# A change to a kernel

A Trainium2 kernel in raw Bass. Each change is traced through the code before it is run; then its result is given, and at the end why.

## The inputs

From the reference program:

~~~python
D_MODEL = 1024
BATCH = 1
SEQ = 128
DEPTH = 2
DEC_BATCH = 1
DEC_SEQ = 256
PAST_LEN = 128
GRID_W = 64
N_HEADS = 8
N_KV_HEADS = 4
HEAD_DIM = 64
KV_GROUP = N_HEADS // N_KV_HEADS
ROPE_THETA = 10000.0
Q_BLOCK = 128
ATTN_Q_W = N_HEADS * HEAD_DIM
ATTN_KV_W = N_KV_HEADS * HEAD_DIM
GMLP_GROUPS = 4
GMLP_CHUNK = 128
GMLP_GROUP_W = 128
GMLP_W = GMLP_GROUPS * GMLP_GROUP_W
DN_HEADS = 4
DN_DK = 128
DN_DV = 128
DN_W = DN_HEADS * DN_DV
DN_CHUNK = 64
CONV_K = 5
N_DIR = 2
N_BRANCH = 3
BRANCH_W = 512
IN_SIZES = (ATTN_Q_W, ATTN_KV_W, ATTN_KV_W, GMLP_W, GMLP_W, 3 * DN_W, N_DIR * DN_HEADS, N_DIR * DN_HEADS, DN_W, N_BRANCH * D_MODEL)
IN_W = sum(IN_SIZES)
FFN_DIM = 2816
N_EXPERTS = 8
TOP_K = 2
EXPERT_DIM = 1408
N_MOD = 6
EPS = 1e-6
kernel_name = 'hybrid_diffusion_prefix_trunk_step'
~~~

The reference program's inputs, by name, type and shape:

~~~text
x_prompt: float32 [1, 128, 1024]
x_sample: float32 [1, 256, 1024]
cache_attn_k: float32 [1, 2, 128, 4, 64]
cache_attn_v: float32 [1, 2, 128, 4, 64]
state_delta: float32 [1, 2, 2, 4, 128, 128]
c: float32 [1, 1024]
c_ctx: float32 [1024]
ada_w: float32 [2, 1024, 6144]
ada_b: float32 [2, 6144]
norms: float32 [2, 4, 1024]
w_in: float32 [2, 1024, 7184]
qk_norm: float32 [2, 2, 64]
gmlp_norm: float32 [2, 512]
gmlp_ws: float32 [2, 4, 128, 128]
gmlp_bs: float32 [2, 4, 128]
dn_conv: float32 [2, 5, 1536]
dn_a_log: float32 [2, 2, 4]
dn_dt_bias: float32 [2, 2, 4]
dn_norm: float32 [2, 128]
w_branch: float32 [2, 3, 512, 1024]
w_out: float32 [2, 1024, 1024]
ffn_w_gate: float32 [1, 1024, 2816]
ffn_w_up: float32 [1, 1024, 2816]
ffn_w_down: float32 [1, 2816, 1024]
moe_router: float32 [1, 1024, 8]
moe_w_gate: float32 [1, 8, 1024, 1408]
moe_w_up: float32 [1, 8, 1024, 1408]
moe_w_down: float32 [1, 8, 1408, 1024]
~~~

## The kernel

This version passes the check below. Parts that the changes do not touch are left out, as marked.

~~~python
import math
from contextlib import ExitStack
import numpy as np
import concourse.bass as bass
from concourse import mybir
F32 = mybir.dt.float32
F32R = mybir.dt.float32r
BF16 = mybir.dt.bfloat16
U32 = mybir.dt.uint32
I32 = mybir.dt.int32
ALU = mybir.AluOpType
ACT = mybir.ActivationFunctionType
AX = mybir.AxisListType
P = 128
D = 1024
KT = D // P
DEPTH = 2
CTX, LAT = 128, 256
TOK = CTX + LAT
NT = TOK // P
# ... lines 21 to 26 left out
NE, ED = 8, 1408
EPS = 1e-6
TOP_K, SLOTS = 2, P
NI = 1 + (TOP_K * TOK + (NE - 1) * (SLOTS - 1)) // SLOTS + 1
MIN_ITEMS = TOP_K * TOK // SLOTS
FG, FE = FFN // P, ED // P
C_QA, C_KA, C_U, C_V, C_DN, C_BA, C_Z, C_GATE = 0, 512, 1024, 1536, 2048, 3584, 3600, 4112
NSLOT = 4
SLOT = 4096
CROW = CTX + LAT + 4 * (CONV_K // 2)
# ... lines 37 to 44 stand in the diff
        + [spot for s in range(1, LAST + 1) for spot in ((f"w{s}", 2), (f"u{s}", 4 if s < LAST else 3))]
        + [("uw", 3), ("ws0", 3), ("so0", 4), ("ws1", 3)])
MASKED = -30000.0
ADA_FIRST = (0, 1, 2, 3)
ADA_AT = (dict(p=(4, 5, 6), d0=(7,), d1=(), oc=(8, 9), wo=(10, 11), nb=(12, 13), n4=(14, 15)),
# ... lines 50 to 54 left out
PER = dict(proj_mm=N_PROJ, proj_ev=N_PROJ, x_rt=6, x_dg=6, xt_p=16, h_a=8, h_d=8, h_hi=16, h_v=16,
           y_mm=6, y_rt=6, xk=6, gr_mm=8, gr_ev=8,
           pads=1, conv=12, silu=3, dsq=1, dst=9, droot=1, qkn=9, kvt_mm=6, kvt_ev=6,
           ba_v=1, ba_l=1, g_ok=1, gc_mm=1, gc_v=1, gc_e=1, beg=1,
# ... lines 59 to 69 left out
def constants():
# ... lines 71 to 76 left out
    for t in range(LAT // P):
# ... lines 78 to 105 left out
def build(nc, cst_d, x_prompt, x_sample, cache_k, cache_v, state_in, c, c_ctx, ada_w, ada_b, norms, w_in, qk_norm,
# ... lines 107 to 109 left out
    with ctx:
# ... lines 111 to 123 left out
        GT = sb_at("gates", 24 * TOK)
        CV = sb_at("conv", 12 * COUT)
        KK_ = sb("ktok", NT * 512)
# ... lines 127 to 132 left out
        sm = sb("small", SMALL)
        def v3(ap, a):
            return ap.rearrange("p (a b) -> p a b", a=a)
# ... lines 136 to 140 left out
        pre = v3(GT[:, 0:12 * CROW], 12)
# ... lines 142 to 146 left out
        ident, inclL, inclU, same, ones = (cst[:, i * P:(i + 1) * P] for i in range(5))
# ... lines 148 to 212 left out
        hT_hi = v3(upper("hT_hi", "work", 7168, KT * TOK)[:, :], KT)
        hT_lo = v3(upper("hT_lo", "hT", 0, KT * TOK)[:, :], KT)
        granules = upper("w_gran", "work", 3072, SLOT)[:, :].rearrange("p (g k n) -> p g k n", g=4, k=KT)
        ba_hi, ba_lo = (v3(x, KT) for x in (lambda b: (b[:, 0:P], b[:, P:2 * P]))(upper("ba_split", "oT", 4352, 2 * P)))
        hid_hi = v3(upper("hid_hi", "gates", 0, FG * TOK)[:, :], FG)
        hid_lo = v3(upper("hid_lo", "conv", 0, FG * TOK)[:, :], FG)
        hidf = v3(GT[:, FG * TOK:FG * TOK + 2 * TOK], 2)
        ada_buf = RX[:, 6144:7168]
        o_hi, o_lo = v3(upper("o_hi", "work", 1536, 12 * TOK)[:, :], 12), v3(upper("o_lo", "oT", 0, 12 * TOK)[:, :], 12)
        wb_hi = [v3(upper(n, w, f, 12 * 256)[:, :], 12) for n, w, f in (("wb_hi_a", "work", 7168), ("wb_hi_b", "hT", 0))]
        merged_hi, merged_lo = (v3(upper(n, w, f, KT * TOK)[:, :], KT) for n, w, f in (("merged_hi", "gates", 0), ("merged_lo", "conv", 1536)))
# ... lines 224 to 237 left out
        def kk(n):
            m_off[1] += n
            assert m_off[1] <= NT * 512
            return KK_[:, m_off[1] - n:m_off[1]]
        xslots, yslots = (nc.dram_tensor(n, (NI * SLOTS, D), F32, kind="Internal").ap() for n in ("xslots", "yslots"))
        xg_hi, xg_lo = (v3(gt_split(f"xg_{p}", KT * SLOTS), KT) for p in ("hi", "lo"))
        ehid_hi, ehid_lo = (v3(gt_split(f"ehid_{p}", FE * SLOTS), FE) for p in ("hi", "lo"))
# ... lines 245 to 249 left out
        before, item = v3(route[:, 2 * P:2 * P + NE * NE], NE), route[:, 2 * P + NE * NE:NROUTE]
# ... lines 251 to 259 left out
        lrow = kk(TOK)
# ... lines 261 to 274 left out
        ba = v3(small(48), NT)
        beta, gg, t1, t2, beg, edec, eg = (v3(small(24), NT) for _ in range(7))
# ... lines 277 to 280 left out
        expa, dtb = small(8), small(8)
        betaL = small(24).rearrange("p (a x n) -> p a x n", a=3, x=2)
        stats = small(108)
        ass, amx, anm, ars = stats[:, 0:36], stats[:, 36:60], stats[:, 60:84], stats[:, 84:108]
        vss, oss = small(3), small(12)
        xss, yss = small(3), small(3)
        m8, i8, i8f = (stats[:, 24 * i:24 * (i + 1)] for i in range(3))
# ... lines 288 to 293 stand in the diff
        banks = ctx.enter_context(nc.psum_tensor("bank", [P, 8 * 512], F32))
        B = [banks[:, 512 * i:512 * (i + 1)] for i in range(8)]
        def two(b, w):
            return banks[:, 512 * b:512 * (b + 2)].rearrange("p (b n) -> p b n", b=2)[:, :, 0:w]
        s_slot = [sem(f"slot{i}_full") for i in range(NSLOT)]
        S = {n: sem(n) for n in PER}
        (cst_in, mask_in, rows_in, x_in, bf_ok, rt_mm, rt_ev, sc_zero, sc_ok, ada_mm, ada_ev, ada_t, ada_cp, mod_ok, lw_in, cache_in, parked,
         unparked, kv_out, st_out, st_in, y_out, gu_g, gu_u, gu_s, gu_f, gu_hi, gu_h, w_hi, w_lo, down_mm, rl_mm, rl_e, ht_mm, ht_ev, route_in,
         ots_full, mw_hi, mv_lo, th_mm, hh_ok, hl_ok, ga_lo, mg_mm, msg_ok, mh_ok, ga_mm, ga_ev, dn_mm, yt_ok,
         route_ok, s_zero, zero_out, rows0, rows1, rows2, xs_in, ys_out, y_a, y_s, xo_ev, sp_turn, act_step, dve_step, pool_step) = (sem(n) for n in (
            "cst_in mask_in rows_in x_in bf_ok rt_mm rt_ev sc_zero sc_ok ada_mm ada_ev ada_t ada_cp mod_ok lw_in cache_in parked "
# ... lines 305 to 313 left out
        def wait(eng, name, layer, n):
            if PER[name] * layer + n > 0:
                eng.wait_ge(S[name], PER[name] * layer + n)
# ... lines 317 to 324 left out
        WIN_END = [4, 8, 12, T_A + 3, T_A + 6, T_UV + 3, T_UV + 6] + [T_G + 4 * (i + 1) for i in range(6)] + [T_Z + 3]
        FF_GU, FF_DN = 11, 6
        order = [("ada", n) for n in ADA_FIRST]
        for layer, at in enumerate(ADA_AT):
# ... lines 329 to 337 left out
        WIN_END = [4, 8, 12, T_A + 3, T_A + 6, T_UV + 3, T_UV + 6] + [T_G + 4 * (i + 1) for i in range(6)] + [T_Z + 3]
# ... lines 339 to 345 left out
        def wblock(layer, i, m, split=False):
            s0 = slot(at_ring("w", layer, i)) * SLOT
            return v3((ringS if split else ring)[:, s0:s0 + SLOT], KT)[:, :, P * m:P * (m + 1)]
        def raw_unit(layer, i, split=False):
            s0 = slot(at_ring("w", layer, i)) * SLOT
            return v3((ringS if split else ring)[:, s0:s0 + (12 * 256 if i < 18 else SLOT)], 12 if i < 18 else KT)
        def upper_block(layer, i, m):
            if i < 7:
                return granules[:, m]
            s0 = slot(at_ring("w_hi", layer, i)) * SLOT
            return v3(ringS[:, s0:s0 + SLOT], KT)[:, :, P * m:P * (m + 1)]
        UP_BA, UP_GATE = 4, 29
        def up_n(i, m):
            q = 4 * i + m
            return q if q < 4 else q + 1 if q < 28 else UP_GATE + q - 28
# ... lines 361 to 368 stand in the diff
            return late[spot] if pair == 2 and spot in late else min(24, filled(pair, spot) + 3)
        def dmas(unit):
            if unit < U_MOE and order[unit][0] in ("ff_hi", "w_hi"):
                return 0
# ... lines 373 to 375 left out
        def freed(eng, unit):
# ... lines 377 to 381 left out
            elif kind in ("w", "w_hi"):
                layer, i = at
                if i < 14:
                    wait(eng, "proj_mm", layer, WIN_END[i])
                elif i < 18:
# ... lines 387 to 389 left out
            elif at[0] < FF_GU:
                eng.wait_ge(gu_u, 2 * (at[0] + 1))
            elif at[0] < FF_GU + FF_DN - 1:
# ... lines 393 to 467 left out
        def _(sp):
            def load(unit, dst, src):
                sp.dma_start(dst, src).then_inc(s_slot[slot(unit)], 16)
# ... lines 471 to 473 left out
            for u, (kind, *at) in enumerate(order):
# ... lines 475 to 486 left out
                if kind == "w" and at[1] == 9:
                    sp.wait_ge(s_zero, at[0] + 1)
                    sp.dma_start((xslots, yslots)[at[0]].rearrange("(i p) n -> p i n", p=P),
                                 RX[:, 6144:7168].unsqueeze(1).to_broadcast([P, NI, D])).then_inc(zero_out, 16)
# ... lines 491 to 495 left out
                elif kind == "w":
# ... lines 497 to 499 left out
                    elif i < 18:
                        n0 = 256 * (i - 14)
                        src = w_branch[layer, :, :, n0:n0 + 256].rearrange("b (k p) n -> p (b k) n", p=P)
# ... lines 503 to 516 left out
            def moe_load(e, j):
# ... lines 518 to 521 left out
                if j < M_GU:
                    n0 = 512 * (j // 2)
                    for g, w in enumerate((moe_g, moe_u)):
                        src = w[0, ex, r, n0:n0 + n].rearrange("a (k p) n -> p (a k) n", p=P)
                        sp.dma_start(d[:, :, g], src).then_inc(m_sem(j), 16)
                else:
                    n0 = 512 * ((j - M_GU) // 2)
                    src = moe_d[0, ex, r, n0:n0 + n].rearrange("a (k p) n -> p (a k) n", p=P)
                    sp.dma_start(d[:, :, 0], src).then_inc(m_sem(j), 16)
# ... lines 531 to 571 left out
        def _(pool):
# ... lines 573 to 584 left out
            for layer in range(DEPTH):
                wait(pool, "xk", layer, 0)
                for dst, src in ((v3(baw, KT), w_in[layer, :, C_BA:C_BA + 16].rearrange("(k p) n -> p k n", p=P)),
# ... lines 588 to 592 left out
                    pool.dma_start(dst, src).then_inc(lw_in, 16)
                if layer == 0:
                    pool.dma_start(v3(rtw[:, :], KT), router[0].rearrange("(k p) n -> p k n", p=P)).then_inc(lw_in, 16)
# ... lines 596 to 605 left out
                nc.gpsimd.tensor_tensor(ba_lo, v3(baw, KT), ba_hi.bitcast(F32), ALU.subtract).then_inc(S["p_lo"], 1)
# ... lines 607 to 680 left out
        def _(pe):
            mm = nc.tensor.matmul
            def tr(out, in_):
                return nc.tensor.transpose(out, in_, ident)
# ... lines 685 to 710 left out
            def ada_units(units, b, buf=KK_):
# ... lines 712 to 727 left out
            def gain_row(layer, a, g, half, b):
                for k in range(4):
                    last = mm(B[b][:, k * P:(k + 1) * P], mod[:, layer, a, 4 * half + k, g:g + 1].to_broadcast([P, P]), ident,
                              start=True, stop=True)
                last.then_inc(S["gr_mm"], 1)
# ... lines 733 to 739 stand in the diff
                if k == KT - 1:
                    last.then_inc(S["proj_mm"], 1)
            def feature_tile(layer, n):
                bank_free(layer, n)
# ... lines 744 to 748 left out
            def token_tiles(layer, n, i, between=None):
                for g in range(2):
                    wait(pe, "v_lo" if 4 <= i < 7 else "p_lo", layer, lo_n(i, 2 * g + 1) + 1)
                    if i < 7:
                        hi = [granules[:, 2 * g:2 * g + 2, k] for k in range(KT)]
                    else:
                        s0 = slot(at_ring("w_hi", layer, i)) * SLOT
                        hi = [v3(ringS[:, s0:s0 + SLOT], KT)[:, k, 256 * g:256 * (g + 1)] for k in range(KT)]
                    s0 = slot(at_ring("w", layer, i)) * SLOT
                    lo = v3(ringS[:, s0:s0 + SLOT], KT)[:, :, 256 * g:256 * (g + 1)]
# ... lines 759 to 766 stand in the diff
                            mm(out, hT_hi[:, k, ts], hi[k], start=k == 0, stop=False)
                            mm(out, hT_lo[:, k, ts], hi[k], start=False, stop=False)
                            last = mm(out, hT_hi[:, k, ts], lo[:, k], start=False, stop=k == KT - 1)
                        if g == 1:
                            last.then_inc(S["proj_mm"], 1)
# ... lines 772 to 775 left out
            for layer in range(DEPTH):
# ... lines 777 to 785 left out
                for n in range(12):
                    feature_tile(layer, n)
                    for q, u in enumerate(at["p"]):
                        if n == P_AT[q]:
                            for half in range(2):
# ... lines 791 to 806 stand in the diff
                    wait(pe, "dsq", layer, 1)
                    for j in range(8):
# ... lines 809 to 814 stand in the diff
                        wait(pe, "qkn", layer, j - 1)
                    mm(B[(2, 3, 7)[j % 3]][:, 0:COUT], ident[0:8, j:j + 1].to_broadcast([8, P]), dsq[0:8, 0],
                       start=True, stop=True).then_inc(S["dst"], 1)
                token_tiles(layer, T_UV, 5)
                token_tiles(layer, T_UV + 3, 6)
# ... lines 820 to 829 left out
                for i, j0 in ((0, 8), (1, 4)):
                    for t in range(NT):
                        b = 2 + 3 * i + t
                        if b == 4:
                            wait(pe, "proj_ev", layer, T_UV + 6)
# ... lines 835 to 846 left out
                for half in range(2):
                    wait(pe, "kvt_ev", layer, 4 + half)
                    for a in range(2):
                        for n in range(2):
                            src = (kcache if n else qkv[:, 0, 512:768]) if half == 0 else qkv[:, 1 + n, 512:768]
                            j = 2 * a + n
                            last = tr(B[5 + half][:, j * P:(j + 1) * P], src[:, a * P:(a + 1) * P])
# ... lines 854 to 870 left out
                def at_step(i):
                    t, j = divmod(i, 4)
                    return t, j // 2, j % 2, P if t == 0 else TOK
                def scores(i):
# ... lines 875 to 877 left out
                    for b in range(2):
                        r = slice(64 * b, 64 * b + 64)
# ... lines 880 to 907 left out
                wait(pe, "proj_ev", layer, T_UV + 6)
# ... lines 909 to 1031 left out
                wait(pe, "proj_ev", layer, T_Z)
# ... lines 1033 to 1077 left out
                for t in range(NT):
                    for half in range(2):
                        out, ts, low = y_of(t)[:, 512 * half:512 * (half + 1)], slice(t * P, (t + 1) * P), raw_unit(layer, 18 + half, True)
# ... lines 1081 to 1112 left out
                def gate_up(j, it=None):
                    first = 2 * j + (2 * FF_LOOP * it if it is not None else 0)
                    parts = [(v3(hi, KT), v3(lo, KT)) for _, hi, lo in ff_parts(j)]
                    for n in range(4):
# ... lines 1117 to 1122 left out
                        hi, lo = parts[g]
# ... lines 1124 to 1126 left out
                if layer == 0:
# ... lines 1128 to 1137 left out
                    for u in range(FF_DN):
# ... lines 1139 to 1142 left out
                        hi, lo = v3(hi, len(ks)), v3(lo, len(ks))
                        for t in range(NT):
                            if u == 0 and t == NT - 1:
                                pe.wait_ge(gu_h, FG)
                            ts = slice(t * P, (t + 1) * P)
# ... lines 1148 to 1157 left out
                else:
# ... lines 1159 to 1196 left out
                    def product(outs, j, h, x_hi, x_lo, n_k):
                        hi, lo = m_view(w_upper[j % 2], j), m_view(m_place(j, True), j)
# ... lines 1199 to 1241 left out
        def _(act):
            go = nc.scalar.activation
            link = linker(act, act_step)
            def copy(out, in_):
                return go(out, in_, ACT.Copy)
            act.wait_ge(rt_ev, 4)
            act.wait_ge(sc_zero, 1)
            go(scP[:, :, 0:2], rows[:, 160:176].rearrange("p (s k) -> p k s", s=2), ACT.Silu).then_inc(sc_ok, 1)
            def y_root(layer, idx, t):
                wait(act, "y_mm", layer, NT * idx + t + 1)
                link(go(junk, y_of(t), ACT.Square, accum_out=yss[:, t:t + 1]))
                go(yss[:, t:t + 1], yss[:, t:t + 1], ACT.Sqrt, bias=eps1, scale=1.0 / D).then_inc(S["y_rt"], 1)
            def x_root(layer, idx, t):
                if layer or idx:
                    wait(act, "xk", layer, t + 1 if idx else t + 1 - NT)
                link(go(junk, xt[:, t], ACT.Square, accum_out=xss[:, t:t + 1]))
                go(xss[:, t:t + 1], xss[:, t:t + 1], ACT.Sqrt, bias=eps1, scale=1.0 / D).then_inc(S["x_rt"], 1)
            def row_copies(layer, idx, qs, bank):
                for q in qs:
                    wait(act, "gr_mm", layer, 4 * idx + q + 1)
                    copy(gain_rows[idx][:, q // 2, 512 * (q % 2):512 * (q % 2 + 1)], B[bank[q]][:, :]).then_inc(S["gr_ev"], 1)
            def h_upper(layer, idx, split=True):
                act.wait_ge(mod_ok, 4 * layer + 2 * idx + 1)
                for k in range(0, KT, 2):
                    wait(act, "xt_p", layer, KT * idx + k + 1)
                    for s, lo, hi in SEG:
                        last = go(hT[:, k, lo:hi], B[T_BANK[k % 4]][:, lo:hi], ACT.Identity, bias=mod[:, layer, 3 * idx, k, s:s + 1],
                                  scale=mod[:, layer, 3 * idx + 1, k, s:s + 1])
                    last.then_inc(S["h_a"], 1)
                    if split:
                        for i, made in enumerate(("h_a", "h_d")):
                            wait(act, made, layer, 4 * idx + k // 2 + 1)
                            copy(hT_hi[:, k + i], hT[:, k + i]).then_inc(S["h_hi"], 1)
            def upper_w(layer, i, m):
                q = 4 * i + m
                if m == 0:
                    act.wait_ge(s_slot[slot(at_ring("w", layer, i))], full(at_ring("w", layer, i)))
                    if i >= 7:
                        freed(act, at_ring("w_hi", layer, i))
                if 4 <= q < 16:
                    wait(act, "proj_mm", layer, q - 3)
# ... lines 1283 to 1289 stand in the diff
                if j < 2:
                    freed(act, at_ring("ff_hi", j))
                for raw, hi, _ in ff_parts(j)[only]:
                    copy(hi, raw).then_inc(w_hi, 1)
            def ada_copy(n, b, buf):
                act.wait_ge(ada_mm, n + 1)
                copy(ada_rows(n, buf), B[ada_bank(n, b)][:, :]).then_inc(ada_ev, 1)
            for layer in range(DEPTH):
# ... lines 1298 to 1305 stand in the diff
                        x_root(layer, 0, t)
                    for n in ADA_FIRST:
                        ada_copy(n, 0, KK_)
                upper_w(layer, 0, 0)
# ... lines 1310 to 1314 left out
                for m in range(1, 4):
                    upper_w(layer, 0, m)
                act.wait_ge(lw_in, 16 * (7 + 6 * layer))
                copy(ba_hi, v3(baw, KT)).then_inc(S["w_up"], 1)
# ... lines 1319 to 1331 stand in the diff
                for t in range(NT):
                    wait(act, "proj_mm", layer, T_A + t + 1)
                    for a in range(2):
                        src = B[token_bank(T_A + t)][:, 256 * a:256 * a + 256].rearrange("p (b c d) -> p b c d", b=2, c=2)
                        dst = qkv[:, t, 256 * a:256 * a + 256].rearrange("p (c b d) -> p b c d", b=2, c=2)
                        last = copy(dst, src)
                    last.then_inc(S["proj_ev"], 1)
# ... lines 1339 to 1342 left out
                    go(CV[:, 4 * t * COUT:4 * (t + 1) * COUT], CV[:, 4 * t * COUT:4 * (t + 1) * COUT], ACT.Silu).then_inc(S["silu"], 1)
                wait(act, "silu", layer, 3)
                go(GT[:, 12 * CROW:12 * CROW + 8 * COUT], CV[:, 0:8 * COUT], ACT.Square).then_inc(S["dsq"], 1)
                for m in range(2):
                    upper_w(layer, 5, m)
                wait(act, "dst", layer, 1)
# ... lines 1349 to 1357 stand in the diff
                wait(act, "ba_v", layer, 1)
                link(go(t2, t1, ACT.Abs))
                link(go(t2, t2, ACT.Exp, scale=-1.0))
                go(expa, expa, ACT.Exp)
                go(t2, t2, ACT.Ln, bias=one1).then_inc(S["ba_l"], 1)
                wait(act, "a_ss", layer, 1)
                go(ass, ass, ACT.Sqrt, bias=eps1, scale=1.0 / HD).then_inc(S["a_rt"], 1)
                for m in range(2):
                    upper_w(layer, 6, m)
                for t in range(NT):
                    evac(T_UV + t, uB[:, t], ACT.Gelu_apprx_tanh)
                for m in range(2, 4):
                    upper_w(layer, 6, m)
                for t in range(NT):
                    evac(T_UV + 3 + t, vB[:, t], ACT.Gelu_apprx_tanh)
                wait(act, "proj_ev", layer, T_UV + 6)
                wait(act, "qkn", layer, 9)
                for t in range(NT):
                    link(go(gsc, vB[:, t], ACT.Square, accum_out=vss[:, t:t + 1]))
                go(vss, vss, ACT.Sqrt, bias=eps1, scale=1.0 / 512).then_inc(S["v_rt"], 1)
                wait(act, "gc_v", layer, 1)
                go(edec, edec, ACT.Exp)
                go(egl, egl, ACT.Exp)
                go(eg, gcs, ACT.Exp).then_inc(S["gc_e"], 1)
                wait(act, "kvt_mm", layer, 3)
                for i in range(6):
                    wait(act, "kvt_mm", layer, i + 1)
                    dst = vtok[:, i] if i < 3 else ktok[:, i - 3]
                    copy(dst, v3(B[2 + i][:, :], 4)).then_inc(S["kvt_ev"], 1)
                for i in range(6):
                    wait(act, "tr_mm", layer, i + 1)
                    if i < 3:
                        go(qTt[:, :, i * P:(i + 1) * P], v3(B[2 + i][:, :], 4), ACT.Copy, scale=HD ** -0.5).then_inc(S["tr_ev"], 1)
                    elif i < 5:
                        copy(kTt[:, :, 256 * (i - 3):256 * (i - 2)], v3(B[2 + i][:, :], 2)).then_inc(S["tr_ev"], 1)
                    else:
                        copy(wsT, B[7][:, :]).then_inc(S["tr_ev"], 1)
                for t in range(NT):
                    wait(act, "b_t", layer, t + 1)
                    copy(oT[:, 1, :, t * P:(t + 1) * P], v3(B[5 + t][:, :], 4)).then_inc(S["b_ev"], 1)
                n_at = 4 * NT
                for i in range(n_at + 4):
                    if i < n_at:
                        t, j = divmod(i, 4)
                        w = P if t == 0 else TOK
# ... lines 1403 to 1407 left out
                        for b in range(2):
                            h = 8 * t + 4 * (j // 2) + 2 * b + j % 2
                            last = go(Pb[:, i % 2, b, 0:w], B[2 + 2 * (i % 2) + b][:, 0:w], ACT.Exp, bias=anm[:, 2 * i + b:2 * i + b + 1],
                                      accum_out=ars[:, h:h + 1])
                        last.then_inc(S["at_e"], 1)
                    if 1 <= i <= n_at:
                        j = i - 1
                        w = P if j < 4 else TOK
# ... lines 1416 to 1418 left out
                        copy(PTb[:, j % 2, :, 0:w], two(6, w)).then_inc(S["at_pt"], 1)
                    if i >= 7 and i % 4 == 3:
                        t = i // 4 - 1
                        wait(act, "at_ot", layer, t + 1)
                        copy(oT[:, 0, :, t * P:(t + 1) * P], v3(B[t % 2][:, :], 4)).then_inc(S["at_o"], 1)
                ngate, nup = [0], [3]
                def gates_of(pair, spot):
                    while ngate[0] < filled(pair, spot):
                        evac(T_G + ngate[0], gates[:, ngate[0]], width=TOK)
# ... lines 1428 to 1431 left out
                for pair in range(3):
# ... lines 1433 to 1435 left out
                    for x in range(2):
                        wait(act, "d_d0", layer, 2 * pair + x + 1)
                        go(d_mq[x], d_mq[x], ACT.Exp).then_inc(S["d_e"], 1)
                    for d in range(2):
                        go(D_QEG[d], v3(B[2 + 3 * d][:, :], 4), ACT.Exp).then_inc(S["d_e"], 1)
                    gates_of(pair, "in")
                    wait(act, "d_mt", layer, pair + 1)
                    for x in range(2):
                        copy(D_MT[x], lane_bank(4, x)).then_inc(S["d_we"], 1)
                    gates_of(pair, "turn")
                    for s in range(1, LAST + 1):
                        wait(act, "d_w", layer, 5 * pair + s)
                        for x in range(2):
                            copy(D_W[x], lane_bank(2, x)).then_inc(S["d_we"], 1)
# ... lines 1450 to 1452 left out
                    for half in range(2):
                        copy(D_KWs[:, :, :, CH[half]], kw_bank(half)).then_inc(S["d_uwe"], 1)
# ... lines 1455 to 1457 left out
                go(RX[:, 0:1536], OT[:, 3072:4608], ACT.Square).then_inc(S["oc_sq"], 1)
                wait(act, "oc_v", layer, 1)
                go(oss, oss, ACT.Sqrt, bias=eps1, scale=1.0 / DK).then_inc(S["oc_sq"], 1)
# ... lines 1461 to 1464 left out
                for t in range(NT):
                    wait(act, "oc_mm", layer, 3)
                    copy(oT[:, 2, :, t * P:(t + 1) * P], v3(B[2 + t][:, :], 4)).then_inc(S["oc_ev"], 1)
                wait(act, "proj_ev", layer, T_Z)
                g4 = GT[:, :].rearrange("p (b m n) -> p b m n", b=3, m=KT)
                def sigmoids(q):
                    go(g4[:, :, 2 * q:2 * q + 2], g4[:, :, 2 * q:2 * q + 2], ACT.Sigmoid).then_inc(S["gsig"], 1)
                def split_unit(i):
# ... lines 1473 to 1475 left out
                    copy(wb_hi[(i - 15) % 2], raw_unit(layer, i)).then_inc(S["o_up"], 1)
                def split_out(name):
# ... lines 1478 to 1480 left out
                    copy(wo_upper(name), raw_unit(layer, i)[:, k0:k1]).then_inc(S["o_up"], 1)
                def split_merged(m):
                    wait(act, "br_ev", layer, m + 1)
                    copy(merged_hi[:, m], merged[:, m]).then_inc(S["o_up"], 1)
                sigmoids(0)
                wait(act, "oc_ev", layer, 3)
                for b in range(3):
                    copy(o_hi[:, 4 * b:4 * b + 4], oT[:, b]).then_inc(S["o_up"], 1)
# ... lines 1489 to 1521 left out
                def silu(idx, r, later):
# ... lines 1523 to 1525 left out
                    go(sgb[:, r], B[r][:, 0:TOK], ACT.Silu).then_inc(gu_s, 1)
# ... lines 1527 to 1550 left out
                else:
                    h_upper(layer, 1, False)
                    act.wait_ge(ht_mm, 2 * NT)
                    for n in range(2 * NT):
                        copy(h2tok[:, n // 2, 512 * (n % 2):512 * (n % 2 + 1)], B[H_BANK[n]][:, :]).then_inc(ht_ev, 1)
                    act.wait_ge(route_ok, 2)
                    go(m8[:, 1::8], m8[:, 1::8], ACT.Exp).then_inc(rl_e, 1)
                    go(vss, vss, ACT.Copy).then_inc(ys_out, 1)
                    def gathered(i):
                        for half in range(2):
                            act.wait_ge(ga_mm, 2 * i + half + 1)
                            copy(xg_hi[:, 4 * half:4 * half + 4], v3(B[4 + half][:, :], 4)).then_inc(ga_ev, 1)
                    def hidden_upper(b, i):
                        act.wait_ge(th_mm, M_BLK * i + b + 1)
                        n = b_width(b) // P
                        copy(ehid_hi[:, 4 * b:4 * b + n], v3(B[TURN_BANK[b]][:, 0:n * P], n)).then_inc(hh_ok, 1)
                    def gate_silu(b, i):
                        act.wait_ge(mg_mm, G_IT * i + parts_to(2 * b + 2))
                        n = b_width(b)
                        go(esg[:, 0:n], B[GU_BANK[b][0]][:, 0:n], ACT.Silu).then_inc(msg_ok, 1)
# ... lines 1571 to 1574 left out
                    def out_half(half, i):
                        act.wait_ge(dn_mm, D_IT * i + parts_to(M_GU + 2 * half + 2, M_GU))
                        copy(ytok[:, 512 * half:512 * (half + 1)], B[OUT_BANK[half]][:, :]).then_inc(yt_ok, 1)
# ... lines 1578 to 1619 left out
            for q, b in enumerate((0, 1, 6, 7)):
                wait(act, "gr_mm", DEPTH - 1, 4 + q + 1)
                copy(grow[:, q // 2, 512 * (q % 2):512 * (q % 2 + 1)], B[b][:, :]).then_inc(S["gr_ev"], 1)
            def scaled(t):
                act.wait_ge(moved[t], 64)
                go(yrow[0][:, t], yrow[0][:, t], ACT.Copy, scale=m8[:, 8 * t:8 * t + 1]).then_inc(y_a, 1)
            def sum_root(t):
                act.wait_ge(y_s, t + 1)
                link(go(gjunk, yrow[0][:, t], ACT.Square, accum_out=vss[:, t:t + 1]))
                go(vss[:, t:t + 1], vss[:, t:t + 1], ACT.Sqrt, bias=eps1, scale=1.0 / D).then_inc(S["y_rt"], 1)
# ... lines 1630 to 1636 left out
        def _(dve):
            v = nc.vector
            link = linker(dve, dve_step)
            def note(ins, name, layer, n):
                ins.then_inc(S[name], 1)
                wait(dve, name, layer, n)
# ... lines 1643 to 1648 left out
            for i, (lo, n) in enumerate(((0, 64), (64, 96), (160, 24), (184, 120))):
                dve.wait_ge(rt_mm, 4)
                v.tensor_copy(rows[:, lo:lo + n], B[0][:, i * P:i * P + n]).then_inc(rt_ev, 1)
# ... lines 1652 to 1654 left out
            def ada_take(n, b):
                layer, i = divmod(n, ADA_U)
                dve.wait_ge(ada_t, n + 1)
                dst = mod[:, layer].rearrange("p a k s -> p (a k) s")[:, 4 * i:4 * i + 4]
                v.tensor_tensor(dst, v3(B[ada_bank(n, b)][:, 0:8], 4), bc(adab[:, layer, 4 * i:4 * i + 4], 2), ALU.add).then_inc(ada_cp, 1)
                if i in ADA_DONE:
# ... lines 1661 to 1663 left out
                    if a in (1, 4):
                        link(v.tensor_scalar(m, m, 1.0, None, ALU.add))
                    v.tensor_tensor(m, m, bc(nrmT[:, layer, g], 2), ALU.mult).then_inc(mod_ok, 1)
            def add_step(layer, idx, t):
# ... lines 1668 to 1670 left out
                v.tensor_tensor(xt[:, t], xt[:, t], steps[idx][t], ALU.add).then_inc(S["xk"], 1)
            def x_diag(layer, idx, t):
                wait(dve, "x_rt", layer, NT * idx + t + 1)
                link(v.reciprocal(xss[:, t:t + 1], xss[:, t:t + 1]))
                v.tensor_scalar(diag[:, t], ident, xss[:, t:t + 1], None, ALU.mult).then_inc(S["x_dg"], 1)
            def h_lower(layer, idx, split=True):
                def lower_h(k):
                    wait(dve, "h_hi", layer, KT * idx + k + 1)
                    v.tensor_tensor(hT_lo[:, k], hT[:, k], hT_hi[:, k].bitcast(F32), ALU.subtract).then_inc(S["h_v"], 1)
                dve.wait_ge(mod_ok, 4 * layer + 2 * idx + 1)
                for k in range(1, KT, 2):
                    wait(dve, "xt_p", layer, KT * idx + k + 1)
                    for s, lo, hi in SEG:
                        last = v.tensor_scalar(hT[:, k, lo:hi], B[T_BANK[k % 4]][:, lo:hi], mod[:, layer, 3 * idx + 1, k, s:s + 1],
                                               mod[:, layer, 3 * idx, k, s:s + 1], ALU.mult, ALU.add)
# ... lines 1686 to 1692 left out
            for layer in range(DEPTH):
                at = ADA_AT[layer]
                def lower_block(i, m):
                    wait(dve, "w_up", layer, up_n(i, m) + 1)
                    v.tensor_tensor(wblock(layer, i, m, True), wblock(layer, i, m), upper_block(layer, i, m).bitcast(F32),
# ... lines 1698 to 1706 left out
                v.memset(pre[:, :, 0:2], 0.0)
                v.memset(pre[:, :, CTX + 2:CTX + 6], 0.0)
                note(v.memset(pre[:, :, CROW - 2:CROW], 0.0), "pads", layer, 1)
                for j in range(12):
                    wait(dve, "proj_ev", layer, j + 1)
                    w = cwT[:, layer, :, j]
                    link(v.tensor_scalar(cv[:, j], pre[:, j, 0:COUT], w[:, 0:1], None, ALU.mult))
                    for k in range(1, CONV_K):
                        ins = v.scalar_tensor_tensor(cv[:, j], pre[:, j, k:k + COUT], w[:, k:k + 1], cv[:, j], ALU.mult, ALU.add)
# ... lines 1716 to 1718 left out
                    if j - 1 in P_AT[:len(at["p"])]:
                        ada_take(at["p"][P_AT.index(j - 1)], 2)
                nlow = [0]
                def lower_gates(count):
# ... lines 1723 to 1731 stand in the diff
                v.reciprocal(dsq[0:8, 0], dsq[0:8, 0]).then_inc(S["qkn"], 1)
                for j in range(8):
                    wait(dve, "dst", layer, j + 2)
# ... lines 1735 to 1740 stand in the diff
                link(v.scalar_tensor_tensor(gg, t1, 0.0, t2, ALU.max, ALU.add))
                link(v.scalar_tensor_tensor(gg, gg, -1.0, expa.unsqueeze(1).to_broadcast([P, NT, 8]), ALU.mult, ALU.mult))
                v.tensor_scalar(gm[:, :, 0], gg, chsel[:, 0:1], None, ALU.mult)
                v.tensor_scalar(gm[:, :, 1], gg, chsel[:, 1:2], None, ALU.mult).then_inc(S["g_ok"], 1)
# ... lines 1745 to 1747 left out
                link(v.tensor_tensor(qk, qk, v3(ass, NT).unsqueeze(3).to_broadcast([P, NT, 12, HD]), ALU.mult))
                for t in range(NT):
                    q2 = qkv[:, t, 0:768].rearrange("p (h d) -> p h d", d=HD)
                    v.tensor_tensor(q2[:, 0:8], q2[:, 0:8], qkgain[:, 0:64].unsqueeze(1).to_broadcast([P, 8, HD]), ALU.mult)
                    last = v.tensor_tensor(q2[:, 8:12], q2[:, 8:12], qkgain[:, 64:128].unsqueeze(1).to_broadcast([P, 4, HD]), ALU.mult)
# ... lines 1753 to 1755 left out
                for t in (1, 2):
                    q5 = qkv[:, t, 0:768].rearrange("p (h a f q) -> p h a f q", h=12, a=2, f=2)
                    x1, x2 = q5[:, :, :, 0], q5[:, :, :, 1]
                    cos, sin = (rope[:, t - 1, f].unsqueeze(1).to_broadcast([P, 12, 2, HD // 4]) for f in range(2))
# ... lines 1760 to 1763 left out
                    last = v.tensor_tensor(x2, rt[2], rt[3], ALU.add)
# ... lines 1765 to 1781 left out
                for t in range(NT):
                    wait(dve, "b_mm", layer, t + 1)
                    for g in range(4):
                        gs = slice(g * P, (g + 1) * P)
                        last = v.scalar_tensor_tensor(uB[:, t, gs], B[2 + t][:, gs], bsT[:, layer, g:g + 1], uB[:, t, gs],
                                                      ALU.add, ALU.mult)
                    last.then_inc(S["b_v"], 1)
                n_at = 4 * NT
                for i in range(n_at + 3):
                    if i < n_at:
                        w = P if i < 4 else TOK
# ... lines 1793 to 1806 left out
                for pair in range(3):
# ... lines 1808 to 1838 left out
                    for x in range(2):
                        v.tensor_tensor(D_U[x], D_U[x], eye, ALU.add).then_inc(S["d_t1"], 1)
# ... lines 1841 to 1876 left out
                    for d in range(2):
# ... lines 1878 to 1880 left out
                        else:
                            ins = v.tensor_tensor(osum[:, t], B[3 + 3 * d][:, :], osum[:, t], ALU.add)
                        note(ins, "s_or", layer, 2 * pair + d + 1)
                wait(dve, "oc_sq", layer, 1)
                v.tensor_reduce(oss, RX[:, 0:1536].rearrange("p (n e) -> p n e", e=DK), AX.X, ALU.add).then_inc(S["oc_v"], 1)
# ... lines 1886 to 1890 left out
                for t in range(NT):
                    wait(dve, "proj_ev", layer, T_Z + t + 1)
# ... lines 1893 to 1944 left out
                def lower_parts(j, it=None, only=slice(0, 2)):
                    for g, (raw, hi, lo) in list(enumerate(ff_parts(j)))[only]:
                        dve.wait_ge(w_hi, ff_part(j, it, g))
                        v.tensor_tensor(lo, raw, hi.bitcast(F32), ALU.subtract).then_inc(w_lo, 1)
# ... lines 1949 to 1959 left out
                def hidden(idx, r):
                    dve.wait_ge(gu_s, idx + 1)
                    dve.wait_ge(gu_u, idx + 1)
                    hi, lo = (x[:, bass.ds(idx, 1)].rearrange("p a n -> p (a n)") for x in (hid_hi, hid_lo))
                    v.tensor_tensor(hidf[:, r], B[2 + r][:, 0:TOK], sgb[:, r], ALU.mult).then_inc(gu_f, 1)
                    dve.wait_ge(gu_f, idx + 1)
                    v.tensor_copy(hi, hidf[:, r]).then_inc(gu_hi, 1)
                    dve.wait_ge(gu_hi, idx + 1)
                    v.tensor_tensor(lo, hidf[:, r], hi.bitcast(F32), ALU.subtract).then_inc(gu_h, 1)
# ... lines 1969 to 1993 left out
                else:
                    h_lower(layer, 1, False)
                    dve.wait_ge(rl_mm, 1)
                    v.tensor_copy(lrow[0:NE], B[6][0:NE, 0:TOK]).then_inc(route_ok, 1)
# ... lines 1998 to 2012 left out
                    v.tensor_tensor(sel, *picks, ALU.add).then_inc(route_ok, 1)
# ... lines 2014 to 2026 left out
                    lo, hi = (x.unsqueeze(1).to_broadcast([P, NI, NE]) for x in (e_lo, e_hi))
# ... lines 2028 to 2100 left out
            def y_sum(t):
                dve.wait_ge(y_a, t + 1)
                v.scalar_tensor_tensor(yrow[0][:, t], yrow[1][:, t], m8[:, 8 * t + 1:8 * t + 2], yrow[0][:, t],
                                       ALU.mult, ALU.add).then_inc(y_s, 1)
            def y_add(t):
# ... lines 2106 to 2109 left out
                v.tensor_tensor(yrow[0][:, t], yrow[0][:, t], xt[:, t], ALU.add).then_inc(xo_ev, 1)
# ... lines 2111 to 2136 left out
~~~

## The check

Each version is built for the chip and then run in the instruction-level simulator with its race detector on. The run must end, and the outputs must be finite and agree with the reference within bounds. A version can fail by a data race, a semaphore race, a deadlock, NaN or inf, wrong values, a read of memory that it has not written, or a refusal by the build. The simulator fills memory that was never written with NaN and refuses most reads of bytes that still belong to an earlier tile. The race detector takes semaphore waits and drains, with what follows from them, as order. Queue order serves between TensorE's matmuls and transposes, except in the row-tile case below; on another engine it does not order a compute instruction's write after an earlier compute instruction's read, whatever the distance. It also counts as data races, when nothing orders them, two engines on one PSUM bank and 32-partition quadrant, reads included; two matmuls from different row tiles of one tiling mode into one bank and quadrant; and two Pool instructions in which different Q7 cores both read or both write the same 16 partitions, the cores being counted from each operand's start partition. A wait on an engine's compute instruction covers its earlier compute instructions. Most reads of SBUF or PSUM bytes last written under another tensor's name are refused, padding included.

## Change 1, to the kernel above

~~~diff
--- before.py
+++ after.py
@@ -37,8 +37,8 @@
 COUT = CROW - (CONV_K - 1)
 LAT0 = CTX + 4
 SEG = ((0, 0, CTX), (1, CTX, TOK))
-T_QKV, T_BA, T_A, T_UV, T_G, T_Z = 0, 12, 15, 21, 27, 51
-N_PROJ = 54
+T_QKV, T_BA, T_A, T_BT, T_UV, T_G, T_Z = 0, 12, 13, 19, 20, 26, 50
+N_PROJ = 53
 LEVELS = (1, 2, 4, 8, 16, 32)
 LAST = len(LEVELS) - 1
 FILL = ([("head", 8), ("in", 8), ("turn", 6)]
@@ -288,6 +288,7 @@
         oh0, oh1, comb = (v3(small(24), NT) for _ in range(3))
         scP = small(KT * ADA_M).rearrange("p (k m) -> p k m", k=KT)
         baw = OT[:, 4224:4352]
+        baT = KK_[0:16, 1024:1024 + TOK]
         dngain = sb("dngain", DK)
         diag = v3(sb("diag", TOK)[:, :], NT)
         rtw = sb("routerw", KT * NE)
@@ -361,8 +362,10 @@
         def lo_n(i, m):
             q = 4 * i + m
             return 0 if q == 0 else q - 1 if q < 4 else q if q < 16 else q - 15 if q < 28 else q - 36 if i == 13 else q - 15
+        def feature_bank(n):
+            return B[(n if n < T_G else n + 1) % 2]
         def token_bank(n):
-            u, t = divmod(n - T_A if n < T_G else n - T_Z, NT)
+            u, t = divmod(n - (T_A if n < T_BT else T_UV if n < T_G else T_Z), NT)
             return (0, 1, 4)[t] if u % 2 == 0 else (5, 6, 4)[t]
         def splits_by(pair, spot):
             late = {"uw": 26, "ws0": 27, "so0": 28, "ws1": 28}
@@ -733,7 +736,7 @@
             def bank_free(layer, n):
                 wait(pe, "proj_ev", layer, n - 1)
             def feature_step(layer, n, i, m, k):
-                out, hi, lo = B[n % 2][:, 0:TOK], upper_block(layer, i, m)[:, k], wblock(layer, i, m, True)[:, k]
+                out, hi, lo = feature_bank(n)[:, 0:TOK], upper_block(layer, i, m)[:, k], wblock(layer, i, m, True)[:, k]
                 mm(out, hi, hT_hi[:, k], start=k == 0, stop=False)
                 mm(out, hi, hT_lo[:, k], start=False, stop=False)
                 last = mm(out, lo, hT_hi[:, k], start=False, stop=k == KT - 1)
@@ -759,8 +762,10 @@
                     for t in range(NT):
                         if g == 0 and T_A <= n < T_A + 3:
                             wait(pe, "proj_ev", layer, T_A)
+                        elif g == 0 and n == T_UV and t == 0:
+                            wait(pe, "proj_ev", layer, T_UV)
                         elif g == 0 and n < T_G:
-                            wait(pe, "proj_ev", layer, n + t - 2 if t == 2 or n < T_UV else n + t - 5)
+                            wait(pe, "proj_ev", layer, n + t - 2 if n < T_BT else n if t == 2 else n + t - 5)
                         out = B[token_bank(n + t)][:, 256 * g:256 * (g + 1)]
                         ts = slice(t * P, (t + 1) * P)
                         for k in range(KT):
@@ -791,16 +796,13 @@
                                 ada_quad(u, half, 2)
                         elif n == P_AT[q] + 1:
                             ada_turn(u, 2, KK_)
-                pe.wait_ge(lw_in, 16 * (7 + 6 * layer))
-                for t in range(NT):
-                    n = T_BA + t
-                    bank_free(layer, n)
-                    out, ts = B[n % 2][:, 0:16], slice(t * P, (t + 1) * P)
-                    for k in range(KT):
-                        mm(out, hT_hi[:, k, ts], ba_hi[:, k], start=k == 0, stop=False)
-                        mm(out, hT_lo[:, k, ts], ba_hi[:, k], start=False, stop=False)
-                        last = mm(out, hT_hi[:, k, ts], ba_lo[:, k], start=False, stop=k == KT - 1)
-                    last.then_inc(S["proj_mm"], 1)
+                bank_free(layer, T_BA)
+                out = feature_bank(T_BA)[0:16, 0:TOK]
+                for k in range(KT):
+                    mm(out, ba_hi[:, k], hT_hi[:, k], start=k == 0, stop=False)
+                    mm(out, ba_hi[:, k], hT_lo[:, k], start=False, stop=False)
+                    last = mm(out, ba_lo[:, k], hT_hi[:, k], start=False, stop=k == KT - 1)
+                last.then_inc(S["proj_mm"], 1)
                 token_tiles(layer, T_A, 3)
                 def row_sums():
                     pe.wait_ge(ada_cp, at["p"][-1] + 1)
@@ -809,6 +811,10 @@
                         last = mm(B[2][0:8, 0:COUT], rowsel[j // 4][:, 7 - j:15 - j], dsq[:, j], start=j == 0, stop=j == 7)
                     last.then_inc(S["dst"], 1)
                 token_tiles(layer, T_A + 3, 4, row_sums)
+                wait(pe, "proj_ev", layer, T_A + 1)
+                for t in range(NT):
+                    last = nc.tensor.transpose(B[0][:, 16 * t:16 * (t + 1)], baT[:, t * P:(t + 1) * P], ident[0:16, 0:16])
+                last.then_inc(S["proj_mm"], 1)
                 wait(pe, "qkn", layer, 1)
                 for j in range(8):
                     if j >= 3:
@@ -1283,7 +1289,7 @@
                 elif 16 <= q < 28 and m < 2:
                     wait(act, "half_mm", layer, i - 3)
                 elif 16 <= q < 28:
-                    wait(act, "proj_mm", layer, T_A + 3 * (i - 3))
+                    wait(act, "proj_mm", layer, (T_A + 3, T_A + 6, T_UV + 3)[i - 4])
                 copy(upper_block(layer, i, m), wblock(layer, i, m)).then_inc(S["w_up"], 1)
             def ff_upper(j, it=None, only=slice(0, 2)):
                 ff_arrived(act, j, it)
@@ -1298,8 +1304,8 @@
                 at = ADA_AT[layer]
                 def evac(n, out, func=ACT.Copy, width=512):
                     wait(act, "proj_mm", layer, n + 1)
-                    b = token_bank(n) if T_A <= n < T_G or n >= T_Z else n % 2
-                    go(out, B[b][:, 0:width], func).then_inc(S["proj_ev"], 1)
+                    src = B[token_bank(n)] if T_A <= n < T_G or n >= T_Z else feature_bank(n)
+                    go(out, src[:, 0:width], func).then_inc(S["proj_ev"], 1)
                 if layer == 0:
                     act.wait_ge(x_in, 32)
                     for t in range(NT):
@@ -1319,13 +1325,13 @@
                 wait(act, "pads", layer, 1)
                 for j in range(12):
                     wait(act, "proj_mm", layer, j + 1)
-                    copy(pre[:, j, 2:2 + CTX], B[j % 2][:, 0:CTX])
-                    copy(pre[:, j, CTX + 6:CTX + 6 + LAT], B[j % 2][:, CTX:TOK]).then_inc(S["proj_ev"], 1)
+                    copy(pre[:, j, 2:2 + CTX], feature_bank(j)[:, 0:CTX])
+                    copy(pre[:, j, CTX + 6:CTX + 6 + LAT], feature_bank(j)[:, CTX:TOK]).then_inc(S["proj_ev"], 1)
                     upper_w(layer, (j + 4) // 4, j % 4)
                     if j in P_AT[:len(at["p"])]:
                         ada_copy(at["p"][P_AT.index(j)], 2, KK_)
-                for t in range(NT):
-                    evac(T_BA + t, ba[:, t], width=16)
+                wait(act, "proj_mm", layer, T_BA + 1)
+                copy(baT, feature_bank(T_BA)[0:16, 0:TOK]).then_inc(S["proj_ev"], 1)
                 act.wait_ge(parked, 16 * (layer + 1))
                 for m in range(2):
                     upper_w(layer, 4, m)
@@ -1349,9 +1355,11 @@
                 go(dsq[0:8, 0], B[2][0:8, 0:COUT], ACT.Sqrt, bias=l2eps[0:8]).then_inc(S["droot"], 1)
                 for t in range(NT):
                     evac(T_A + 3 + t, qkv[:, t, 512:1024])
+                wait(act, "proj_mm", layer, T_BT + 1)
+                copy(ba, v3(B[0][:, 0:48], NT)).then_inc(S["proj_ev"], 1)
                 for m in range(2, 4):
                     upper_w(layer, 5, m)
-                wait(act, "proj_ev", layer, T_A + 6)
+                wait(act, "proj_ev", layer, T_BT + 1)
                 go(asq, qkv[:, :, 0:768], ACT.Square).then_inc(S["a_sq"], 1)
                 go(beta, ba[:, :, 0:8], ACT.Sigmoid)
                 act.wait_ge(lw_in, 16 * (7 + 6 * layer))
@@ -1723,9 +1731,6 @@
                     while nlow[0] < count:
                         lower_block(7 + nlow[0] // 4, nlow[0] % 4)
                         nlow[0] += 1
-                wait(dve, "proj_ev", layer, T_BA + 3)
-                dve.wait_ge(lw_in, 16 * (7 + 6 * layer))
-                note(v.tensor_tensor(t1, ba[:, :, 8:16], dtb.unsqueeze(1).to_broadcast([P, NT, 8]), ALU.add), "ba_v", layer, 1)
                 for q in range(16, 22):
                     lower_block(q // 4, q % 4)
                 wait(dve, "droot", layer, 1)
@@ -1735,6 +1740,9 @@
                     v.tensor_tensor(cv[:, j], cv[:, j], B[(2, 3, 7)[j % 3]][:, 0:COUT], ALU.mult).then_inc(S["qkn"], 1)
                 lower_block(5, 2)
                 lower_block(5, 3)
+                wait(dve, "proj_ev", layer, T_BT + 1)
+                dve.wait_ge(lw_in, 16 * (7 + 6 * layer))
+                note(v.tensor_tensor(t1, ba[:, :, 8:16], dtb.unsqueeze(1).to_broadcast([P, NT, 8]), ALU.add), "ba_v", layer, 1)
                 wait(dve, "a_sq", layer, 1)
                 v.tensor_reduce(ass, asq.rearrange("p t (h d) -> p (t h) d", d=HD), AX.X, ALU.add).then_inc(S["a_ss"], 1)
                 wait(dve, "ba_l", layer, 1)
~~~

### Trace

1. Hunks in order.
- Constants: T_BA 12 (one tile), T_A 13, new T_BT 19, T_UV 20, T_G 26, T_Z 50, N_PROJ 53.
- `baT = KK_[0:16, 1024:1408]`, a new view.
- `feature_bank` new (banks 0/1); `token_bank` gets three bases.
- `feature_step` uses `feature_bank`.
- `token_tiles` waits on `proj_ev` rewritten.
- PE: the `lw_in` wait and three [128,16] products leave; one [16,384] product into `feature_bank(12)`.
- PE: three transposes of `baT` into B[0][:, 0:48], one `proj_mm`.
- ACT `upper_w`: explicit tuple of `proj_mm` values.
- ACT `evac`, conv copies: `feature_bank`.
- ACT: copy to `baT`; later copy to `ba`; `proj_ev` wait T_BT + 1.
- DVE: the `t1` addition moves after `lower_block(5, 3)`.

2. Do the counts agree with N_PROJ = 53? On PE, `proj_mm` gets 12 features, 1 BA, 3 + 3 token tiles, 1 transpose group, 6 UV, 24 gates, 3 Z: 53. ACT increments `proj_ev` 12, 1, 3, 3, 1 (the `ba` copy), 6, 24, 3: 53. Both match PER, so layer 1 offsets hold. WIN_END becomes 4, 8, 12, 16, 19, 23, 26, then 30..50, then 53; each is the count after its unit's last product. Unit i=4 ends at 19 and i=5 at 23, past the transpose's number 20.

3. Bank parity. Features 0..11 and BA use n % 2; BA (12) takes bank 0. `bank_free(layer, T_BA)` waits 11, which covers feature 10's evacuation from bank 0. Gates: T_G = 26 gives (26+1) % 2 = 1, and the old 27 % 2 was 1; gate 49 gives 0, as old 50 did. `evac` chooses `feature_bank` for n in 26..49, the same map as the PE side. Z: n - 50 gives banks 0, 1, 4. Any other literal n % 2 in omitted lines cannot be inspected.

4. Token tile banks.
- n=13..15: u=0, banks 0, 1, 4. At g=0 the wait is `proj_ev` 13, which includes the BA copy out of bank 0.
- n=16..18: u=1, banks 5, 6, 4. Waits are 14, 15, 16. Bank 4 was tile 15, freed at 16.
- n=20..22: `token_bank` subtracts T_UV, banks 0, 1, 4. t=0 takes the new branch and waits 20, so the `ba` copy (the 20th increment) has left B[0]. t=1 waits 16 and bank 1 (tile 14) needed 15. t=2 waits n=20; bank 4 (tile 18) needed 19.
- n=23..25: banks 5, 6, 4. Waits 18, 19, 23; needed 17, 18, 23.
Every reuse has an evacuation wait at least as large as required.

5. Could the BA product read `ba_hi` or `ba_lo` too early now that PE lost its `lw_in` wait? That wait never ordered the split copies. ACT does `act.wait_ge(lw_in, ...)`, writes `ba_hi` and increments `w_up`. Pool writes `ba_lo` with `p_lo`. `lo_n` gives q=3 the value 2 and q=4 the value 4, so index 3 is the BA split. The lines in `feature_tile` that wait are left out, but the token form shows `lo_n(...) + 1`; feature 4 on that rule waits 5 and covers `ba_lo`. At the very next printed use, ordering must already hold for features 4..11, whose low blocks come from the same sequence. The chain lw_in → ACT → Pool → PE also covers later PE reads of small weights loaded under `lw_in`, with the same total 16*(7+6*layer).

6. Shapes of the product: `ba_hi[:, k]` is [128,16] as stationary operand, `hT_hi[:, k]` is [128,384] moving, result [16,384] in 1536 bytes, one bank. `hi·hi`, `hi·lo` and `lo·hi` are all present with swapped sides, so the value is the transpose of the old one. start at k=0, rest accumulate; nothing else is open in bank 0.

7. Transposes: input [16,128] at partition 0, identity [16,16], output [128,16] at columns 16t. That is in.T @ identity, legal by shape, with fp32 on both sides. All three start at row 0, so they are in one row tile. Is PSUM bank 0 free and `baT` written? The wait is `proj_ev` 14: increment 13 is the `baT` copy, 14 is the evacuation of tile 13 from bank 0. Both are closed by that line. The three outputs are disjoint columns and nothing accumulates, so clearing bits between them harms nothing. `row_sums` is in B[2].

8. `copy(ba, v3(B[0][:, 0:48], NT))` follows `proj_mm` ≥ 20. `ba` is [128,3,16], source is the same; token t lands in `ba[:, t]`. Columns 0:8 go to beta and 8:16 to `t1`, as before, since row r of `baT` is BA column r.

9. Who else uses KK_[1024:1408]? `ada_copy(..., KK_)` by ACT runs earlier in the j loop; its PE reads (`ada_turn` at P_AT+1) precede the BA product. ACT waits `proj_mm` 13 before writing `baT`, and a wait on PE covers its earlier instructions, so even an overlap is ordered. `ktok` is written after `kvt_mm`, later on PE than the transposes. Any DVE temporaries there for rope come after its wait on `proj_ev` 20, which follows the transposes' reads. The view carries KK_'s own name. Where `kcache` and the other temporaries sit is left out, so a DMA into KK_ in this window cannot be excluded or shown.

10. `upper_w`: i=4 waits 16, i=5 waits 19, i=6 waits 23. Granules 2, 3 of i=4 replace those of i=3, whose tiles are 13..15, done at 16. i=5 replaces i=4, done at 19. i=6 replaces i=5, done at 23.

11. Is there a cycle? ACT: `baT` copy, `upper_w(4)`, evacuate 13..15, silu, dsq, `upper_w(5, 0..1)`, wait `dst` 1, root, evacuate 16..18, wait `proj_mm` 20, `ba` copy, `upper_w(5, 2..3)`, wait `proj_ev` 20, `a_sq`, wait `ba_v`. PE: the transposes come before `wait(pe, "qkn", layer, 1)` and need only 14. DVE: lower blocks 16..21 need `upper_w(5, 1)`; then droot, the eight norms, `lower_block(5, 2)` and (5, 3), `proj_ev` 20, `ba_v`, then `a_sq`. ACT issues `a_sq` before waiting `ba_v`; DVE raises `ba_v` before waiting `a_sq`. PE's UV wait of 20 needs only ACT work already reachable. No cycle.

12. Did the removed early DVE wait guard anything else? Blocks 16..21 wait on `w_up` themselves, and the reciprocal waits `droot`. `t1` is read by ACT only after `ba_v`, and `gg` after `ba_l`. The late `lw_in` wait cannot be met by layer 1 loads, since Pool first waits on `xk` of layer 0's end.

13. Weighing: no printed line yields a fault. The riskiest access is the transpose into B[0] reading `baT`, closed by `wait(pe, "proj_ev", layer, T_A + 1)`; the reuse of B[0] by UV is closed by the new T_UV wait. The residual doubt is the unseen occupancy of KK_. The forecast is a pass.

Verdict before the run: it passes the check (chance of passing: 84 in 100).

### Result

The version passed the check. It also gave the right result on a Trainium2 chip.

## Why change 1 passed

A near version failed with a data race:

~~~text
RaceCondition: Single-core race (core 0)
READ(small) without proper synchronization with prior op WRITE(small) which is Activation instruction #93, but this READ is only synchronized with Activation instructions through #92.
Prior Instruction I-10653 : ACT Activation wait:S[proj_mm]>=20 out=[dt.float32@small_set:[[858, 128], [1, 48]]] in=[dt.float32@bank_set:[[4096, 128], [1, 48]], 0, 1, 0] func=ActivationFunctionType.Copy  update:S[proj_ev]++1
Current Instruction I-10660 : ACT Activation out=[dt.float32@small_set+48:[[858, 128], [1, 24]]] in=[dt.float32@small_set:[[858, 128], [16, 3], [1, 8]], 0, 1, 0] func=ActivationFunctionType.Sigmoid 
~~~

From that version to this one:

~~~diff
--- before.py
+++ after.py
@@ -1360,5 +1360,5 @@
                 for m in range(2, 4):
                     upper_w(layer, 5, m)
-                wait(act, "proj_ev", layer, T_A + 6)
+                wait(act, "proj_ev", layer, T_BT + 1)
                 go(asq, qkv[:, :, 0:768], ACT.Square).then_inc(S["a_sq"], 1)
                 go(beta, ba[:, :, 0:8], ACT.Sigmoid)
~~~

In the new order `copy(ba, v3(B[0][:, 0:48], NT)).then_inc(S["proj_ev"], 1)` is the 20th `proj_ev` increment of a layer, after 12 features, one `baT` copy and six token tiles. Shortly afterwards ACT reads 24 of those 48 columns, eight per token tile, in `go(beta, ba[:, :, 0:8], ACT.Sigmoid)`. The line that keeps this right is `wait(act, "proj_ev", layer, T_BT + 1)`, that is 19 + 1 = 20 in layer 0 and 73 in layer 1.

The near version waited for `T_A + 6` = 19, which covers ACT's work only up to the last `qkv` evacuation. Its message names exactly this pair: I-10653, waiting `S[proj_mm]>=20` and writing 48 columns of `small`, and I-10660, the Sigmoid that reads 24 of them. In the kernel before the change T_A was 15, so `T_A + 6` was 21, while the BA evacuations were increments 13 to 15 and were covered.

The deciding rule comes from the message: the read was ordered only through Activation instruction #92, and the write is #93, so place in the ACT queue does not count as completion. The Trainium skill's VectorE page supports it for the chip: it reports a ScalarE accumulator output read stale as the next op's `scale`. The near version's chip behaviour is not run. DVE's read of `ba` has its own wait of 20.

The trace in hindsight. The forecast was right, but the deciding pair was never tested. Step 8 placed the `ba` copy and step 11 listed "wait `proj_ev` 20, `a_sq`" only while looking for a cycle; no step asked what orders the Sigmoid's read of `ba`, and step 13 named the transpose's read of `baT` as the riskiest. Steps 2 to 4 and 10 recount correctly. Step 5 on `ba_lo` and step 9 on the occupancy of KK_ rested on left-out lines; the simulator pass settles both for the checker, and the chip run gave the right result.

To carry over. When a producer moves to a later number of a shared counter, recompute every wait that used to cover it, including waits on the producer's own engine such as `T_A + 6` before the Sigmoid, against the new increment number.
